# A change to a kernel

A Trainium2 kernel in raw Bass for eight cores. Each change is traced through the code before it is run; then its result is given, and at the end why.

## The inputs

From the reference program:

~~~python
D_MODEL = 1024
BATCH = 1
SEQ = 512
DEPTH = 1
N_MEM = 256
EPS = 1e-6
ATTN_HEADS = 8
ATTN_KV_HEADS = 2
ATTN_HEAD_DIM = 64
WINDOW = 128
ATTN_BLOCK = 128
REL_BUCKETS = 32
REL_MAX_DIST = 128
DN_HEADS = 8
DN_KEY_DIM = 64
DN_VALUE_DIM = 64
DN_CONV = 5
DN_CHUNK = 64
MEM_HEADS = 4
MEM_HEAD_DIM = 128
D_FF = 2816
FFN_CONV = 3
N_BRANCH = 3
ATTN_Q = ATTN_HEADS * ATTN_HEAD_DIM
ATTN_KV = ATTN_KV_HEADS * ATTN_HEAD_DIM
DN_QK = DN_HEADS * DN_KEY_DIM
DN_V = DN_HEADS * DN_VALUE_DIM
MEM_Q = MEM_HEADS * MEM_HEAD_DIM
IN_SPLITS = (ATTN_Q, ATTN_KV, ATTN_KV, DN_QK, DN_QK, DN_V, DN_V, 2 * DN_HEADS, 2 * DN_HEADS, MEM_Q, N_BRANCH * D_MODEL)
D_IN = sum(IN_SPLITS)
kernel_name = "hybrid_gated_swa_deltanet_memory_encoder"
_drawn_inputs = setup_inputs
def setup_inputs(seed: int = 0) -> dict:
    key = jax.random.key(seed)
    ks = jax.random.split(key, 26)
    f32 = jnp.float32
    L = DEPTH
    def nrm(k, shape, scale):
        return jax.random.normal(k, shape, f32) * scale
    def gain(k, shape):
        return 1.0 + 0.05 * jax.random.normal(k, shape, f32)
    dt = jnp.exp(jax.random.uniform(ks[9], (L, 2, DN_HEADS), f32, math.log(1e-3), math.log(1e-1)))
    return {
        "x": nrm(ks[0], (BATCH, SEQ, D_MODEL), 1.0),
        "mem": nrm(ks[1], (BATCH, N_MEM, D_MODEL), 1.0),
        "rel_bias_table": nrm(ks[2], (REL_BUCKETS, ATTN_HEADS), 0.5),
        "norm_mix_g": gain(ks[3], (L, D_MODEL)),
        "w_in": nrm(ks[4], (L, D_MODEL, D_IN), D_MODEL ** -0.5),
        "attn_q_norm_g": gain(ks[5], (L, ATTN_HEAD_DIM)),
        "attn_k_norm_g": gain(ks[6], (L, ATTN_HEAD_DIM)),
        "attn_sink": nrm(ks[7], (L, ATTN_HEADS), 1.0),
        "dn_conv_w": nrm(ks[8], (L, DN_CONV, 2 * DN_QK + DN_V), DN_CONV ** -0.5),
        "dn_a_log": jnp.log(jax.random.uniform(ks[10], (L, 2, DN_HEADS), f32, 1.0, 16.0)),
        "dn_dt_bias": dt + jnp.log(-jnp.expm1(-dt)),
        "dn_out_norm_g": gain(ks[11], (L, DN_VALUE_DIM)),
        "mem_norm_g": gain(ks[12], (L, D_MODEL)),
        "mem_w_kv": nrm(ks[13], (L, D_MODEL, 2 * MEM_Q), D_MODEL ** -0.5),
        "mem_q_norm_g": gain(ks[14], (L, MEM_HEAD_DIM)),
        "mem_k_norm_g": gain(ks[15], (L, MEM_HEAD_DIM)),
        "w_br_attn": nrm(ks[16], (L, ATTN_Q, D_MODEL), ATTN_Q ** -0.5),
        "w_br_dn": nrm(ks[17], (L, DN_V, D_MODEL), DN_V ** -0.5),
        "w_br_mem": nrm(ks[18], (L, MEM_Q, D_MODEL), MEM_Q ** -0.5),
        "w_out": nrm(ks[19], (L, D_MODEL, D_MODEL), D_MODEL ** -0.5),
        "norm_ffn_g": gain(ks[20], (L, D_MODEL)),
        "ffn_w_up": nrm(ks[21], (L, D_MODEL, 2 * D_FF), D_MODEL ** -0.5),
        "ffn_conv_w": nrm(ks[22], (L, FFN_CONV, 2 * D_FF), FFN_CONV ** -0.5),
        "ffn_conv_b": nrm(ks[23], (L, 2 * D_FF), 0.01),
        "ffn_w_down": nrm(ks[24], (L, D_FF, D_MODEL), D_FF ** -0.5),
    }
def setup_inputs(seed=0):
    import zlib
    import numpy as np
    out = dict(_drawn_inputs(seed))
    spreads = {}
    factors = {'attn_q_norm_g': 8.0,
     'attn_k_norm_g': 8.0,
     'attn_sink': 8.0,
     'dn_out_norm_g': 15.179,
     'mem_norm_g': 8.0,
     'mem_q_norm_g': 8.0,
     'mem_k_norm_g': 8.0,
     'ffn_conv_b': 30.087,
     'rel_bias_table': 8.0,
     'norm_ffn_g': 6.062}
    for name, (base, spread) in spreads.items():
        noise = np.random.default_rng([zlib.crc32(name.encode()), seed]).standard_normal(out[name].shape)
        drawn = base * np.exp(spread * noise) if base else spread * noise
        out[name] = __import__('jax').numpy.asarray(drawn.astype(out[name].dtype))
    for name, factor in factors.items():
        out[name] = (out[name] * factor).astype(out[name].dtype)
    return out
~~~

## The kernel

This version passes the check below. Parts that the changes do not touch are left out, as marked.

~~~python
import numpy as np
import concourse.bass as bass
from concourse import mybir
from contextlib import ExitStack
CORES = 8
D, SEQ, P = 1024, 512, 128
KT = D // P
N_MEM = 256
MT = N_MEM // P
D_FF = 2816
EPS = 1e-6
AH, AKV, AD = 8, 2, 64
WINDOW, BUCKETS, MAX_DIST = 128, 32, 128
DH, DK = 8, 64
TAPS, CHUNK = 5, 64
MH, MD = 4, 128
ATTN_Q, ATTN_KV, DN_W, MEM_Q = AH * AD, AKV * AD, DH * DK, MH * MD
C_AQ = 0
C_AKV = C_AQ + ATTN_Q
C_DN = C_AKV + 2 * ATTN_KV
C_DZ = C_DN + 3 * DN_W
C_BA = C_DZ + DN_W
C_MQ = C_BA + 4 * DH
C_GATE = C_MQ + MEM_Q
NEG = -1e30
HB = 4
LEVELS = 6
OWN = SEQ // CORES
T = OWN + 2
HALF = T // 2
HALO = TAPS // 2
PIECE = CHUNK + 2 * HALO
OTHERS = CORES - 1
OWN_W = T + 2 * HALO
XW = 548
BANK_W = XW // 2
CONV_W = BANK_W - 2 * HALO
XT = 5
OWN_COLS = OWN_W
DQ_W = HALF + CHUNK + 2 * HALO + 3
TILES = 5
CW = TILES * P
FREE_COL = CW - CHUNK
SLOTS = 6
KEYS = 2 * P + T
BIAS_N = KEYS + T
X_COL = [0] + [OWN_W + P * t for t in range(XT - 1)]
X_N = [OWN_W] + [P] * (XT - 2) + [XW - OWN_W - P * (XT - 2)]
# ... lines 49 to 54 stand in the diff
WHOLE_FROM, WHOLE_EVERY = 6, 4
def piece_column(j):
    return OWN_W + PIECE * (j - 1)
def places(core):
    ahead = [(OWN * j + 1, 1) for j in range(core + 1, CORES)]
    before = [(OWN * j - 1, 0) for j in range(core)]
    return ahead + before
def slot_tile(s):
    return 0 if s < 2 else s - 1
KEY_GROUPS = ((0, P), (P, T), (P + T, P))
CONST_COLS = {}
# ... lines 66 to 76 left out
    upto, after, incl, strict = [], [], [], []
    use = np.zeros((2, P, SLOTS))
    for s in range(SLOTS):
        back = direction[s][half][:, None] == 1
# ... lines 81 to 99 left out
    own = OWN * core - 1 + n
# ... lines 101 to 104 left out
    key = OWN * core - 1 - WINDOW + np.arange(KEYS)
# ... lines 106 to 129 left out
N_PARAM = PARAM_AT
def product_units(key):
# ... lines 132 to 143 stand in the diff
        return [("mem_w_kv", 2 * i, 2, [(512 * key[1], 512)]) for i in range(4)]
    if kind == "by":
# ... lines 146 to 150 left out
    if kind == "down":
        return [("ffn_w_down", i, 1, [(0, D)]) for i in range(FT)]
# ... lines 153 to 159 stand in the diff
POOL_SCALES = 3
SQUARES = 4
LANE_APART = 7
# ... lines 163 to 169 stand in the diff
    fine, n = pieces(*key), PARTS[key[0]] // 2
    return [fine[i:i + n] for i in range(0, len(fine), n)]
def flat(steps):
    return sum((s if isinstance(s, list) else [s] for s in steps), [])
# ... lines 174 to 179 left out
def lane_stages(slots, apart):
    each = [slot_stages(s) for s in slots]
    length = max(apart * k + len(st) for k, st in enumerate(each))
    return [sum((st[i - apart * k] for k, st in enumerate(each) if 0 <= i - apart * k < len(st)), []) for i in range(length)]
WEIGHTS = {"decs": 0.5, "dec": 0.9, "levw": 0.65, "levy": 1.25, "uw": 1.3, "mn": 1.4, "chain": 1.3, "scanv": 2, "scans": 2, "attn_s": 2.2, "mscore": 1.7,
# ... lines 185 to 206 stand in the diff
    others = halves("gate", 0, 0) + halves("gate", 0, 1) + halves("z")
    attention = [("mkT",), ("qT",), ("aT",), ("mqT",)] + [("bias_keys", i) for i in range(4)] + [("mscore",), ("attn_s", 0), ("attn_m", 0), ("attn_e", 0), ("mscale",), ("attn_d", 0),
# ... lines 209 to 216 left out
    fill = flat(fill)
    lane = lane_stages((2, 3, 4, 5, 0, 1), LANE_APART)
    first = next(i for i, stage in enumerate(lane) if ("mn", 5, 1) in stage) + 1
    for k, st in enumerate([("state0",)] + [("chain", k) for k in range(1, OTHERS)]):
# ... lines 221 to 225 left out
    for st in lane:
# ... lines 227 to 235 left out
    merge, first, second = halves("by", 2, 1), pieces("wout", 0), pieces("wout", 1)
# ... lines 237 to 246 left out
ORDER = walk_order()
G_FIRST, D_FIRST, U_FIRST, NTH, UNITS, LAST_USE, UNIT_DONE = {}, {}, {}, {}, [], [], []
# ... lines 249 to 251 left out
    D_FIRST[STEP] = D_AT
# ... lines 253 to 269 left out
    return sum(ends_unit(o) for o in ORDER[:ORDER.index(step)])
def ring_places(n, *more, units=range(len(UNITS))):
    queue, out, places_ = [(i, None, 0) for i in range(n)], {}, n
# ... lines 273 to 277 left out
        slot, before, nth = queue.pop(0)
# ... lines 279 to 288 left out
RAW_PLACE = ring_places(RAW_N, *zip(RAW_SINCE, RAW_MORE))
# ... lines 290 to 292 left out
for NUMBER, (_, BEFORE, _) in RAW_PLACE.items():
# ... lines 294 to 302 left out
for NUMBER, (_, BEFORE, _) in HI_PLACE.items():
# ... lines 304 to 314 left out
def encoder_layer(nc, W, out, stop=None):
    F, R = mybir.dt.float32, mybir.dt.float32r
    ALU, ACT, AX = mybir.AluOpType, mybir.ActivationFunctionType, mybir.AxisListType
    X = AX.X
    order = ORDER if stop is None else ORDER[:stop]
    n_units = sum(map(ends_unit, order))
    ctx = ExitStack()
    with ctx:
        base = (nc.sbuf_base + 31) // 32 * 32
        end = nc.sbuf_usable_end
        at_end = [0]
        def place(name, shape, offset, dt=F):
            size = int(np.prod(shape[1:])) * 4
            at_end[0] = (offset + size + 31) // 32 * 32
            assert base + offset + size <= end, (name, base + offset + size, end)
            return nc.alloc_sbuf_tensor_at(name, shape, dt, offset=base + offset)
        def after(name, shape, dt=F):
            return place(name, shape, at_end[0], dt)
        def signal(name):
            return ctx.enter_context(nc.semaphore(name))
# ... lines 335 to 340 left out
        hown_hi = after("hown_hi", [P, KT, OWN_COLS], R)
        hown_lo = after("hown_lo", [P, KT, OWN_COLS], R)
# ... lines 343 to 347 left out
        st_a = after("st_a", [P, 16])
        st_d = after("st_d", [P, TILES + 1, DH])
        st_m = after("st_m", [P, 16])
        st_o = after("st_o", [P, DH])
        st_s = after("st_s", [P, 8, 4])
        g_slot = after("g_slot", [P, SLOTS, DH])
        b_slot = after("b_slot", [P, SLOTS, DH])
# ... lines 355 to 360 stand in the diff
        x0 = at_end[0]
        key_squares = place("key_squares", [P, SQUARES, DN_W], late0)
        at_end[0] = x0
        dn_nat = after("dn_nat", [P, 2 * TILES + 1, DN_W])
        l0 = at_end[0]
# ... lines 366 to 368 left out
        xt = place("xt", [P, XT, D], x0)
        hT_hi = place("hT_hi", [P, KT, XW], l0, R)
# ... lines 371 to 382 stand in the diff
        ba = after("ba", [P, TILES, 32])
        sp = after("sp", [P, 2, TILES, 16])
        w_ba = after("w_ba", [P, KT, 4 * DH])
# ... lines 386 to 394 left out
        kk, ku = dec, dec
        nn = after("nn", [P, 4, HB, CHUNK])
# ... lines 397 to 408 stand in the diff
        o1 = after("o1", [P, 2, HB, CHUNK])
        zs = after("zs", [P, DN_W])
# ... lines 411 to 418 left out
        hkey_hi = after("hkey_hi", [P, KT, 2, P], R)
        hkey_lo = after("hkey_lo", [P, KT, 2, P], R)
# ... lines 421 to 428 left out
        y_hi = after("y_hi", [P, 3, 4, T], R)
        y_lo = after("y_lo", [P, 3, 4, T], R)
# ... lines 431 to 436 stand in the diff
        w_hi_more = after("w_hi_more", [P, HI_MORE[0], UNIT], R)
        assert at_end[0] <= room_end
        at_end[0] = here
# ... lines 440 to 444 left out
        xo = place("xo", [T, D], l0)
        g_ffn = after("g_ffn", [T, D])
# ... lines 447 to 460 stand in the diff
        bias_rows = nc.dram_tensor("bias_rows", (AH, BIAS_N), F)
        def const(name, rows=slice(0, P), cols=None):
            c0, n = CONST_COLS[name]
            lo, hi = (0, n) if cols is None else cols
            return cst[rows, c0 + lo:c0 + hi]
# ... lines 466 to 470 left out
        def param(name, i=0, n=1, rows=slice(0, P)):
            return par[rows, PARAM_COLS[name] + i:PARAM_COLS[name] + i + n]
        g_full, d_full = signal("g_full"), signal("d_full")
        g_free = [signal(f"g_free{i}") for i in range(G_N)]
        d_free = [signal(f"d_free{i}") for i in range(D_N)]
# ... lines 476 to 479 left out
        ident_in, gmix_in, params_in, consts_in, mem_in, gmem_in, ba_in, table_in, bias_out, bias_in, xo_in, gffn_in, stored = (signal(n) for n in (
            "ident_in", "gmix_in", "params_in", "consts_in", "mem_in", "gmem_in", "ba_in", "table_in", "bias_out", "bias_in", "xo_in", "gffn_in", "stored"))
        table_ready, ss_made, var_made, sqrt_made, x_scaled, m_scaled, part_hi, hown_made = (signal(n) for n in (
            "table_ready", "ss_made", "var_made", "sqrt_made", "x_scaled", "m_scaled", "part_hi", "hown_made"))
        hkey_made = signal("hkey_made")
        tap_made, dn_silu, ba_rounded, ba_split, sp_made, softplus_made, beta_made, slots_made = (signal(n) for n in (
            "tap_made", "dn_silu", "ba_rounded", "ba_split", "sp_made", "softplus_made", "beta_made", "slots_made"))
        dn_inverse, dn_scaled, a_scaled, mk_scaled, mq_scaled, bias_masked, keys_scaled, keys_squared = (signal(n) for n in (
# ... lines 488 to 493 stand in the diff
        ua_made, conv_made, silu_made, glu_made, y2_in, pads_zero, out_made = (signal(n) for n in (
            "ua_made", "conv_made", "silu_made", "glu_made", "y2_in", "pads_zero", "out_made"))
# ... lines 496 to 499 left out
        for st in ORDER:
# ... lines 501 to 503 left out
            elif st[0] in ("attn_o", "mout", "h2T"):
                HI_AT[st] = hi_count
# ... lines 506 to 511 stand in the diff
            return NTH[st]
        def f_level(s, hb, l):
# ... lines 514 to 541 left out
        def runs_of(src, first, step, n):
            v = src[:, first:first + CHUNK]
            return bass.AP(tensor=v.tensor, offset=v.offset, ap=[v.ap[0], [step, n], [1, CHUNK]])
        def compact(dst, first, n):
            return dst[:, P + CHUNK * (first - 1):P + CHUNK * (first - 1 + n)].rearrange("p (j n) -> p j n", j=n)
        def decay_of(kind, s, hb, rows=slice(0, P)):
# ... lines 548 to 550 left out
        def _(sync):
            ident = CONST_COLS["upto"][0]
            sync.dma_start(xt[:, 0, :], W["xs"][0]).then_inc(x_in[0], 16)
            sync.dma_start(g_mix[:], W["norm_mix_g"].to_broadcast([P, D])).then_inc(gmix_in, 16)
            sync.dma_start(cst[:, 0:ident], W["consts"][:, 0:ident]).then_inc(ident_in, 16)
            for t in range(1, XT):
                sync.dma_start(xt[:, t, :], W["xs"][t]).then_inc(x_in[t], 16)
            sync.dma_start(par[:], W["params"]).then_inc(params_in, 16)
            def load_unit(u):
                slot, before, _ = RAW_PLACE[u]
# ... lines 561 to 563 left out
                elif u in RAW_SINCE:
                    for f in area_fills(RAW_SINCE.index(u)):
                        sync.wait_ge(d_free[f % D_N], f // D_N + 1)
                sync.dma_start(raw_of(u), W["stream"][u]).then_inc(raw_loaded[slot], 16)
            done = min(RAW_N, n_units)
# ... lines 569 to 576 stand in the diff
                    sync.wait_ge(d_free[fx % D_N], fx // D_N + 1)
            sync.dma_start(mx[:], W["mem"].rearrange("(t p) d -> p t d", p=P)).then_inc(mem_in, 16)
            sync.dma_start(g_mem[:], W["mem_norm_g"].to_broadcast([P, D])).then_inc(gmem_in, 16)
            seen = 0
            for st in order:
                if st[0] == "bias_a":
                    f = D_FIRST[st]
                    sync.wait_ge(d_free[f % D_N], f // D_N + 1)
                    sync.dma_start(bias_rows.ap(), bT[0:AH, :]).then_inc(bias_out, 16)
                if st == pieces("mkv", 1)[-1]:
                    sync.wait_ge(bias_out, 16)
                    sync.wait_ge(g_full, G_FIRST[st[1]] + MT)
# ... lines 589 to 609 left out
        def _(pe):
# ... lines 611 to 629 left out
            def transposes(f, sources, perm, rows):
                bank = d_claim(f)
                keep_clock(bank)
                for i, src in enumerate(sources):
                    last = nc.tensor.transpose(bank[:, i * rows:(i + 1) * rows], src, perm)
                last.then_inc(d_full, 1)
# ... lines 636 to 642 left out
            def product_piece(key, i, part_):
# ... lines 644 to 663 left out
                if u in WHOLE:
# ... lines 665 to 669 left out
                    for k in range(nk):
                        if parts > 1 and part_ != k * (parts - 1):
                            continue
                        src = yd[:, k0 + k, :] if kind == "by" else m_[:, k0 + k, :] if kind == "wout" else h2_whole[:, k0 + k, :]
# ... lines 674 to 679 left out
                for k in range(nk):
                    kt = k0 + k
                    for n in range(3):
                        if (3 * k + n) * parts // (3 * nk) != part_:
# ... lines 684 to 699 stand in the diff
                            for b in range(MT):
                                last = mm(banks[b][:, :], x_[:, kt, b * P:(b + 1) * P], w[:, k, :], start=start, stop=stop)
# ... lines 702 to 707 stand in the diff
                            rows, src = T, (h2_hi, h2_lo)[part][:, kt, :]
                        for b in range(f_count):
# ... lines 710 to 712 left out
                elif part_ == parts - 1:
# ... lines 714 to 729 stand in the diff
            def decs(s, hb):
# ... lines 731 to 734 left out
                mm(bank[:, 0:HB * CHUNK], slot_mask("after", s), dec[:, b, 0].rearrange("p h c -> p (h c)"), start=True, stop=True).then_inc(d_full, 1)
            def dec_(s, hb):
                f, t = D_FIRST[st], slot_tile(s)
                banks = [d_claim(f + p) for p in range(2)]
# ... lines 739 to 881 left out
            for st in order:
# ... lines 883 to 913 left out
                        last = nc.tensor.transpose(bank[:, 32 * t:32 * t + 32], baT[:, t * P:(t + 1) * P], const("ident", slice(0, 4 * DH), (0, 4 * DH)))
                    last.then_inc(d_full, 1)
                elif kind == "gates_b":
                    bank = d_claim(f)
                    pe.wait_ge(slots_made, 1)
# ... lines 919 to 925 left out
                    for kind_, mask in enumerate(("upto", "after")):
                        for s in range(SLOTS):
                            o = 8 * SLOTS + (kind_ * SLOTS + s) * 8
                            last = mm(bank[:, o:o + 8], slot_mask(mask, s), g_slot[:, s, :], start=True, stop=True)
# ... lines 930 to 939 stand in the diff
                    for c in range(4):
# ... lines 941 to 1039 left out
                        last = nc.tensor.transpose(bank[:, c * P:(c + 1) * P], o_nat[:, c * P:(c + 1) * P], const("ident"))
# ... lines 1041 to 1054 left out
        def _(act):
            steps = [0]
            copy, activation = nc.scalar.copy, nc.scalar.activation
            def link(ins):
                steps[0] += 1
                ins.then_inc(act_step, 1)
                act.wait_ge(act_step, steps[0])
            def splits(place_):
                for u in SPLITS[place_]:
# ... lines 1064 to 1066 left out
                    copy(hi_of(u), raw_of(u)).then_inc(hi_made, 1)
            def filled(f):
                act.wait_ge(d_full, f + 1)
                return db[f % D_N]
            def g_filled(f):
                act.wait_ge(g_full, f + 1)
                return gb[f % G_N]
# ... lines 1074 to 1076 left out
            def free(ins, f):
                ins.then_inc(d_free[f % D_N], 1)
# ... lines 1079 to 1116 stand in the diff
                    copy(baT[:, 0:P].rearrange("p (h n) -> p h n", h=2), runs_of(banks[0], HALO, HALF, 2))
# ... lines 1118 to 1125 stand in the diff
                    g_done(copy(mq_n[0:T, :], g_filled(fg)[0:T, :]), fg)
                elif kind == "mkv":
# ... lines 1128 to 1131 left out
                elif kind == "gate":
                    _, b, h = key
                    dst = tgd[:, h, :] if b == 2 else tg[:, h, :]
                    if b == 2:
                        for fd in range(D_FIRST[("dec", 1, 1)], D_FIRST[("dec", 1, 1)] + 2):
                            act.wait_ge(d_free[fd % D_N], fd // D_N + 1)
                    if b == 1:
                        fy = G_FIRST[("by", 0, h)]
                        act.wait_ge(g_free[fy % G_N], fy // G_N + 1)
# ... lines 1141 to 1152 left out
            for place_, st in enumerate(order):
# ... lines 1154 to 1163 left out
                elif kind == "mxn":
                    act.wait_ge(mem_in, 16)
                    activation(memsq[:], mx[:, a[0], :], ACT.Square, accum_out=st_x[:, 5 + a[0]:6 + a[0]]).then_inc(ss_made, 1)
                    root(st_x[:, 5 + a[0]:6 + a[0]])
                elif kind == "x":
                    for j in range(2):
                        src = filled(f + j)[:, :].rearrange("p (k n) -> p k n", k=4)[:, :, 0:X_N[a[0]]]
                        copy(hT_hi[:, 4 * j:4 * j + 4, X_COL[a[0]]:X_COL[a[0]] + X_N[a[0]]], src).then_inc(part_hi, 1)
                elif kind == "mx":
                    for j in range(2):
                        src = filled(f + j)[:, :].rearrange("p (k n) -> p k n", k=4)
# ... lines 1175 to 1182 stand in the diff
                    act.wait_ge(sp_made, 1)
# ... lines 1184 to 1278 left out
        def _(dve):
            v = nc.vector
            steps = [0]
            def link(ins):
                steps[0] += 1
                ins.then_inc(dve_step, 1)
                dve.wait_ge(dve_step, steps[0])
# ... lines 1286 to 1291 left out
            def filled(f):
                dve.wait_ge(d_full, f + 1)
                return db[f % D_N]
            def g_filled(f):
                dve.wait_ge(g_full, f + 1)
                return gb[f % G_N]
# ... lines 1298 to 1301 left out
            def free(ins, f):
                ins.then_inc(d_free[f % D_N], 1)
            def wide(ap, n=64):
                return ap.unsqueeze(len(ap.shape)).to_broadcast(list(ap.shape) + [n])
# ... lines 1306 to 1320 left out
            def squares(dst, src, d, room_):
                rows, width = src.shape[0], src.shape[1]
                link(v.tensor_tensor(room_[0:rows, 0:width], src, src, ALU.mult))
                link(v.tensor_reduce(dst, room_[0:rows, 0:width].rearrange("p (h d) -> p h d", d=d), X, ALU.add))
            def low_part(dst, bank, hi, n, scale=None):
                dve.wait_ge(part_hi, n + 1)
                if scale is None:
                    return v.tensor_tensor(dst, bank, hi.bitcast(F), ALU.subtract)
                return v.scalar_tensor_tensor(dst, bank, scale, hi.bitcast(F), ALU.mult, ALU.subtract)
# ... lines 1330 to 1339 stand in the diff
                            if j == 4:
                                ins.then_inc(g_free[(fg + b) % G_N], 1)
                        if j < 4:
                            link(ins)
                elif kind == "by":
                    _, b, h = key
                    fy = g_filled(fg)
                    gate = ("gate", b, h)
# ... lines 1348 to 1350 left out
                    if b == 0:
                        v.scalar_tensor_tensor(m_, t_, 1.0, fy[0:T, :], ALU.add, ALU.mult).then_inc(g_free[fg % G_N], 1)
                    else:
                        v.scalar_tensor_tensor(t_, t_, 1.0, fy[0:T, :], ALU.add, ALU.mult).then_inc(g_free[fg % G_N], 1)
# ... lines 1355 to 1373 left out
            for place_, st in enumerate(order):
# ... lines 1375 to 1388 left out
                elif kind == "mxn":
# ... lines 1390 to 1393 left out
                    v.scalar_tensor_tensor(mx[:, m, :], mx[:, m, :], st_x[:, 5 + m:6 + m], g_mem[:], ALU.mult, ALU.mult).then_inc(m_scaled, 1)
                elif kind == "x":
                    for j in range(2):
                        src = filled(f + j)[:, :].rearrange("p (k n) -> p k n", k=4)[:, :, 0:X_N[a[0]]]
                        at = (slice(None), slice(4 * j, 4 * j + 4), slice(X_COL[a[0]], X_COL[a[0]] + X_N[a[0]]))
                        free(low_part(hT_lo[at], src, hT_hi[at], HI_AT[st] + j), f + j)
                elif kind == "mx":
                    for j in range(2):
# ... lines 1402 to 1408 stand in the diff
                    fb = D_FIRST[("baT",)]
                    evacuated(fb)
                    dt = param("dt", 0, 16).unsqueeze(1).to_broadcast([P, TILES, 16])
                    v.tensor_tensor(sp[:, 0], ba[:, :, 16:32], dt, ALU.add).then_inc(sp_made, 1)
                elif kind == "gates_a":
                    dve.wait_ge(softplus_made, 1)
                    link(v.scalar_tensor_tensor(sp[:, 0], sp[:, 0], 0.0, sp[:, 1], ALU.max, ALU.add))
# ... lines 1416 to 1430 stand in the diff
                        evacuated(D_FIRST[("nat", 0 if j == 0 else 2, t)])
                        n = t if j == 0 else TILES
# ... lines 1433 to 1454 left out
                elif kind == "mknorm":
                    by_root(st_m[:, 0:8], ("mknorm", 1))
                    for m in range(MT):
                        x3 = mkn[:, m, :].rearrange("p (h d) -> p h d", d=MD)
                        ins = v.tensor_tensor(x3, x3, wide(st_m[:, 4 * m:4 * m + 4], MD), ALU.mult)
                    ins.then_inc(mk_scaled, 1)
                elif kind == "anorm":
                    link(v.memset(st_a[:], 1.0))
                    g_evacuated(G_FIRST[("aq",)])
# ... lines 1464 to 1480 stand in the diff
                    squares(st_m[0:T, 8:12], mq_n[0:T, :], MD, tmp)
                    mean(st_m[0:T, 8:12], MD)
                elif kind == "mqnorm2":
                    by_root(st_m[0:T, 8:12], ("mqnorm",), MD ** -0.5)
                    x3 = mq_n[0:T, :].rearrange("p (h d) -> p h d", d=MD)
                    v.tensor_tensor(x3, x3, wide(st_m[0:T, 8:12], MD), ALU.mult).then_inc(mq_scaled, 1)
                elif kind == "attn_s":
# ... lines 1488 to 1490 left out
                    else:
                        dve.wait_ge(d_full, D_FIRST[("attn_p", 0)] + 3)
# ... lines 1493 to 1661 left out
        def _(pool):
# ... lines 1663 to 1665 left out
            def link(ins):
                steps[0] += 1
                ins.then_inc(pool_step, 1)
                pool.wait_ge(pool_step, steps[0])
# ... lines 1670 to 1673 left out
            def wide(ap, n=64):
                return ap.unsqueeze(len(ap.shape)).to_broadcast(list(ap.shape) + [n])
            def four(ap):
                return ap.unsqueeze(1).to_broadcast([ap.shape[0], HB, CHUNK])
            def add_output(s, hb):
                f = D_FIRST[("scanv" if s else "scans", s, hb)]
                pool.wait_ge(d_free[f % D_N], f // D_N + 1)
                dst = heads(o_nat[:, 256 * hb:256 * hb + 256])
                if s == 0:
                    say(g_.tensor_copy(dst, o1[:, hb]), o_added)
# ... lines 1684 to 1689 stand in the diff
                f = D_FIRST[st]
                if kind == "hown":
                    for t in range(2):
                        for j in range(2):
                            fx = D_FIRST[("x", t)] + j
                            pool.wait_ge(d_free[fx % D_N], fx // D_N + 1)
                    g_.tensor_copy(hown_hi[:], hT_hi[:, :, 0:OWN_COLS])
                    say(g_.tensor_copy(hown_lo[:], hT_lo[:, :, 0:OWN_COLS]), hown_made)
                elif kind == "hkey":
                    for t in range(2, XT):
                        for j in range(2):
                            fx = D_FIRST[("x", t)] + j
                            pool.wait_ge(d_free[fx % D_N], fx // D_N + 1)
# ... lines 1703 to 1806 left out
    for u, (name, k0, nk, cols) in enumerate(UNITS):
# ... lines 1808 to 1817 left out
    w_ba = np.asarray(inputs["w_in"])[0, :, C_BA:C_BA + 4 * DH]
# ... lines 1819 to 1828 left out
~~~

## The check

Each version is built for the chip and then run in the instruction-level simulator with its race detector on. The run must end, and the outputs must be finite and agree with the reference within bounds. A version can fail by a data race, a semaphore race, a deadlock, NaN or inf, wrong values, a read of memory that it has not written, or a refusal by the build. The simulator fills memory that was never written with NaN and refuses most reads of bytes that still belong to an earlier tile.

## Change 1, to the kernel above

~~~diff
--- before.py
+++ after.py
@@ -49,6 +49,7 @@
 UP_BLOCKS = 2 * D_FF // 512
 FT = D_FF // P
 UNIT = 1024
+DNS_AT = 43008
 RAW_N, HI_N = 5, 3
 RAW_MORE, HI_MORE = (4, 3, 5), (3, 0, 2)
 UP_SPLIT_EARLY = 5
@@ -132,12 +133,10 @@
     kind = key[0]
     if kind == "dn":
         return [("w_in", 0, KT, [(C_DN + DN_W + key[1] * P, P)])]
-    if kind == "dq":
-        return [("w_in", 0, KT, [(C_DN + key[1] * P, P)])]
     if kind == "akv":
         return [("w_in", 4 * i, 4, [(C_AKV, 2 * ATTN_KV)]) for i in range(2)]
-    if kind in ("aq", "mq", "z"):
-        return [("w_in", 2 * i, 2, [({"aq": C_AQ, "mq": C_MQ, "z": C_DZ}[kind], 512)]) for i in range(4)]
+    if kind in ("aq", "mq", "z", "dq"):
+        return [("w_in", 2 * i, 2, [({"aq": C_AQ, "mq": C_MQ, "z": C_DZ, "dq": C_DN}[kind], 512)]) for i in range(4)]
     if kind == "gate":
         return [("w_in", 2 * i, 2, [(C_GATE + (0, 2, 1)[key[1]] * D + 512 * key[2], 512)]) for i in range(4)]
     if kind == "mkv":
@@ -153,7 +152,7 @@
     return []
 G_N, D_N = 4, 4
 G_FILLS = {"dn": 2, "bap": 2, "akv": 3, "mkv": 2, "down": 1}
-D_FILLS = {"x": 2, "mx": 2, "baT": 1, "gates_b": 1, "nat": 1, "kT": 5, "qT": 1, "bias_a": 1, "aT": 3, "attn_s": 4, "attn_p": 3, "attn_o": 1,
+D_FILLS = {"x": 2, "mx": 2, "baT": 1, "gates_b": 1, "nat": 1, "kT": 5, "qcT": 1, "qT": 1, "bias_a": 1, "aT": 3, "attn_s": 4, "attn_p": 3, "attn_o": 1,
            "mqT": 1, "mkT": 2, "mscore": 2, "mtrans": 2, "mout": 1, "decs": 1, "dec": 2, "levw": 1, "levy": 1, "uw": 1, "mn": 2,
            "chain": 2, "scanv": 1, "scans": 1, "zT": 1, "oT": 1, "mgT": 1, "h2T": 1, "upT": 1}
 PRODUCTS = ("dn", "dq", "bap", "akv", "aq", "mkv", "mq", "z", "gate", "by", "wout", "up", "down")
@@ -163,7 +162,8 @@
 BURST = 12
 KEEP_LAST = 18
 KEEP_CLOCK = {"attn_p": 2, "mtrans": 2, "mkT": 2, "aT": 2, "attn_o": 3, "mout": 3, "zT": 2, "oT": 4}
-PARTS = {kind: 6 for kind in ("aq", "mq", "z", "gate", "by", "mkv")}
+PARTS = dict({kind: 6 for kind in ("aq", "mq", "dq", "z", "gate", "by", "mkv")}, akv=12)
+PIECE_US = {"akv": 7.8}
 def pieces(*key):
     return [("piece", key, i, part) for i in range(max(1, len(product_units(key)))) for part in range(PARTS.get(key[0], 1))]
 def halves(*key):
@@ -185,22 +185,24 @@
            "attn_p": 1.3, "attn_o": 1.5, "mout": 2.5, "mtrans": 0.9, "aT": 2, "mkT": 0.9}
 def weight(st):
     if st[0] == "piece":
-        return 1.3 * G_FILLS.get(st[1][0], 1) / PARTS[st[1][0]]
+        return PIECE_US.get(st[1][0], 1.3 * G_FILLS.get(st[1][0], 1)) / PARTS[st[1][0]]
     return WEIGHTS.get(st[0], 0.4)
 def up_steps(b):
     return [("upT", b), ("upG", b)] if b >= 0 else []
 def walk_order():
     order = [("xn", 0), ("xn", 1), ("x", 0), ("xn", 2), ("x", 1), ("xn", 3), ("x", 2), ("xn", 4), ("x", 3), ("x", 4), ("hown",), ("hkey",)]
+    natural = [("nat", 0, t) for t in range(TILES)]
+    beside = {0: [("ba_w",)] + pieces("bap") + [("bias_a",)], 1: [("baT",)], 2: [("mxn", 0), ("gates_s",)], 3: [("mxn", 1), ("gates_a",)], 4: [("mx", 0)],
+              5: [("mx", 1)] + natural, 6: [("dnnorm", 0)], 7: [("kT",)]}
     for c in range(8):
-        order += pieces("dn", c)
-        order += {0: [("bias_a",)], 2: [("mxn", 0)], 3: [("mxn", 1)], 4: [("mx", 0)], 5: [("mx", 1)]}.get(c, [])
-    natural = [("nat", 0, t) for t in range(TILES)]
-    order += pieces("bap") + pieces("dq", 0) + [("baT",)] + pieces("dq", 1) + natural[:2] + pieces("dq", 2) + natural[2:4] + pieces("dq", 3) + natural[4:]
-    order += [("gates_s",), ("dnnorm", 0)] + pieces("akv") + [("gates_a",), ("kT",)]
+        order += pieces("dn", c) + beside[c]
     others = halves("mkv", 1)
-    small = [("gates_b",)] + [("nat", 1, t) for t in range(TILES)] + [("nat", 2, 0)]
-    big = halves("aq") + halves("mq")
-    fill = sum(([a, b] for a, b in zip(big, small)), []) + big[len(small):len(small) + 4] + [("anorm",)] + big[len(small) + 4:]
+    small = [("gates_b",)] + [("nat", 1, t) for t in range(TILES)]
+    big = halves("aq") + halves("dq")
+    fill = sum(([a, b] for a, b in zip(big, small)), []) + big[len(small):]
+    fill += pieces("akv")[:12] + [("qcT",)] + pieces("akv")[12:16] + [("q_silu",)] + pieces("akv")[16:24] + [("nat", 2, 0)]
+    big = halves("mq")
+    fill += big[:2] + [("anorm",)] + big[2:]
     first = halves("mkv", 0)
     fill += first[0:2] + [("anorm2",)] + first[2:4] + [("mqnorm",)] + first[4:6] + [("mqnorm2",)] + first[6:]
     fill += others[0:1] + [("mknorm", 0)] + others[1:2] + [("mknorm", 1)] + others[2:4] + [("mknorm", 2)] + others[4:5] + [("dnnorm", 1)] + others[5:7] + [("dnnorm2",)] + others[7:]
@@ -355,6 +357,8 @@
         e_gl = after("e_gl", [P, SLOTS, 2, 4])
         e_in = after("e_in", [P, 2, SLOTS, DH])
         akv_n = after("akv_n", [P, 3, 2 * ATTN_KV])
+        slot_back = place("slot_back", [P, SLOTS, DH], at_end[0] - 3072)
+        at_end[0] += 3072 - 192
         late0 = at_end[0]
         mkn = after("mkn", [P, MT, MEM_Q])
         mv = after("mv", [P, MT, MEM_Q])
@@ -371,12 +375,11 @@
         hT_lo = after("hT_lo", [P, KT, XW], R)
         dnc0 = at_end[0]
         dnc = after("dnc", [P, 3, XW])
-        dqc = after("dqc", [P, 4, DQ_W])
-        dns = after("dns", [P, 8, CW])
+        dns = place("dns", [P, 8, CW], l0 + DNS_AT)
         dqs = after("dqs", [P, 4, P])
         early0 = at_end[0]
-        mx = place("mx", [P, MT, D], x0)
-        memsq = after("memsq", [P, D])
+        mx = place("mx", [P, MT, D], x0 + 3 * D * 4)
+        memsq = place("memsq", [P, D], late0)
         at_end[0] = early0
         room = after("room", [P, DN_W])
         baT = after("baT", [4 * DH, CW])
@@ -397,12 +400,13 @@
         nm = after("nm", [P, 4, 2, HB, CHUNK])
         yx = after("yx", [P, 4, 2, HB, CHUNK])
         wx = after("wx", [P, 4, HB, CHUNK])
+        MN = after("MN", [P, OTHERS + 1, 4, 2, CHUNK])
+        mn_end = at_end[0]
+        qT = after("qT", [P, 4, P])
+        S = after("S", [P, 2, 4, DK])
         kt0 = at_end[0]
         kT = after("kT", [P, 4, TILES, P])
-        qT = after("qT", [P, 4, P])
-        MN = after("MN", [P, OTHERS + 1, 4, 2, CHUNK])
-        mn_end = at_end[0]
-        S = after("S", [P, 2, 4, DK])
+        assert kt0 == l0 + DNS_AT + 4 * CW * 4
         at_ = after("at_", [P, 4, HB, CHUNK])
         vn0 = at_end[0]
         vn = after("vn", [P, 2, HB, CHUNK])
@@ -431,6 +435,8 @@
         zT = after("zT", [P, 4, T])
         yd = after("yd", [P, 4, T])
         tg = after("tg", [T, 2, 512])
+        dq_n = place("dq_n", [OWN_W, DN_W], at_end[0] - 4096)
+        dqc = after("dqc", [P, 4, T])
         here = at_end[0]
         raw_more = place("raw_more", [P, RAW_MORE[0], UNIT], bias0)
         w_lo_more = place("w_lo_more", [P, RAW_MORE[0], UNIT], bias0, R)
@@ -447,14 +453,14 @@
         x2 = after("x2", [T, D])
         xn = after("xn", [T, D])
         m_ = after("m_", [P, KT, T])
-        at_end[0] += 2112
         h2_hi = after("h2_hi", [P, KT, T], R)
         h2_lo = after("h2_lo", [P, KT, T], R)
         h2_whole = after("h2_whole", [P, KT, T])
         u_n = after("u_n", [T, 2, 512])
         u_c = after("u_c", [P, 2, 4, OWN])
         act_ = after("act_", [P, FT, OWN])
-        y2 = after("y2", [P, 512])
+        assert at_end[0] <= mn_end - RAW_MORE[1] * UNIT * 4
+        y2 = place("y2", [P, 512], kt0 + 4096)
         scr2 = after("scr2", [T, 2, 512])
         gb = [ctx.enter_context(nc.psum_tensor(f"g_bank{i}", [P, 512], F)) for i in range(G_N)]
         db = [ctx.enter_context(nc.psum_tensor(f"d_bank{i}", [P, 512], F)) for i in range(D_N)]
@@ -488,6 +494,7 @@
             "dn_inverse", "dn_scaled", "a_scaled", "mk_scaled", "mq_scaled", "bias_masked", "keys_scaled", "keys_squared"))
         attn_max, attn_exp, attn_scaled, mem_max, mem_scaled = (signal(n) for n in ("attn_max", "attn_exp", "attn_scaled", "mem_max", "mem_scaled"))
         h2_made = signal("h2_made")
+        q_tap, q_silu = signal("q_tap"), signal("q_silu")
         b_made, em_made, nm_made, kk_made, egl_made, state_made = (signal(n) for n in ("b_made", "em_made", "nm_made", "kk_made", "egl_made", "state_made"))
         vn_made, o_added, o_scaled, m_summed, m_merged, x2_scaled, x2_rooted = (signal(n) for n in (
             "vn_made", "o_added", "o_scaled", "m_summed", "m_merged", "x2_scaled", "x2_rooted"))
@@ -506,6 +513,8 @@
                 hi_count += 1
         def heads(ap):
             return ap.rearrange("p (h d) -> p h d", d=64)
+        def silu_place(c):
+            return dns[:, (c + 4) % 8, :]
         def unit_no(s, hb):
             return 2 * (s % 2) + hb
         def of_nth(st):
@@ -569,8 +578,8 @@
             for u in range(done):
                 load_unit(u)
             sync.dma_start(btab[0:BUCKETS, :], W["rel_bias_table"]).then_inc(table_in, 16)
+            sync.dma_start(w_ba[:], W["w_ba"]).then_inc(ba_in, 16)
             sync.dma_start(cst[:, ident:], W["consts"][:, ident:]).then_inc(consts_in, 16)
-            sync.dma_start(w_ba[:], W["w_ba"]).then_inc(ba_in, 16)
             for t in range(XT):
                 for j in range(2):
                     fx = D_FIRST[("x", t)] + j
@@ -684,16 +693,15 @@
                             continue
                         start, stop = first and k == 0 and n == 0, final and k == nk - 1 and n == 2
                         w, part = ((hi, 0), (hi, 1), (lo, 0))[n]
-                        if kind in ("dn", "dq"):
+                        if kind == "dn":
                             x_ = (hT_hi, hT_lo)[part]
-                            width = BANK_W if kind == "dn" else DQ_W
                             for b in range(f_count):
-                                last = mm(banks[b][:, 0:width], w[:, k, :], x_[:, kt, b * BANK_W:b * BANK_W + width], start=start, stop=stop)
+                                last = mm(banks[b][:, 0:BANK_W], w[:, k, :], x_[:, kt, b * BANK_W:(b + 1) * BANK_W], start=start, stop=stop)
                             continue
                         if kind == "akv":
-                            beside, x_ = (hkey_hi, hkey_lo)[part][:, kt], (hT_hi, hT_lo)[part][:, kt, :]
-                            for b, src in enumerate((beside[:, 0, :], x_[:, HALO:HALO + P], beside[:, 1, :])):
-                                last = mm(banks[b][:, 0:2 * ATTN_KV], src, w[:, k, :], start=start, stop=stop)
+                            beside, x_ = (hkey_hi, hkey_lo)[part][:, kt], (hown_hi, hown_lo)[part][:, kt, :]
+                            for b, src in enumerate((beside[:, 0, :], x_[:, HALO:HALO + T], beside[:, 1, :])):
+                                last = mm(banks[b][0:KEY_GROUPS[b][1], 0:2 * ATTN_KV], src, w[:, k, :], start=start, stop=stop)
                             continue
                         if kind == "mkv":
                             x_ = (memT_hi, memT_lo)[part]
@@ -702,6 +710,8 @@
                             continue
                         if kind in ("aq", "mq", "gate", "z"):
                             rows, src = T, (hown_hi, hown_lo)[part][:, kt, HALO:HALO + T]
+                        elif kind == "dq":
+                            rows, src = OWN_W, (hown_hi, hown_lo)[part][:, kt, :]
                         elif kind == "by":
                             rows, src = T, (y_hi, y_lo)[part][:, key[1], kt, :]
                         else:
@@ -714,16 +724,17 @@
                     last.then_inc(unit_used, 1)
             def ready_for(key):
                 kind = key[0]
-                if kind in ("dn", "dq", "bap", "akv"):
+                if kind in ("dn", "bap", "akv"):
                     if key == ("dn", 0):
                         evacuated(D_FIRST[("x", XT - 1)])
                         evacuated(D_FIRST[("x", XT - 1)] + 1)
                     if kind == "akv":
                         pe.wait_ge(hkey_made, 1)
+                        pe.wait_ge(hown_made, 1)
                 elif kind == "mkv":
                     evacuated(D_FIRST[("mx", MT - 1)])
                     evacuated(D_FIRST[("mx", MT - 1)] + 1)
-                elif kind in ("aq", "mq", "z", "gate"):
+                elif kind in ("aq", "mq", "dq", "z", "gate"):
                     pe.wait_ge(hown_made, 1)
                 elif kind == "by":
                     evacuated((D_FIRST[("attn_o", 1)], D_FIRST[("mout",)], D_FIRST[("oT",)])[key[1]])
@@ -930,10 +941,16 @@
                     last.then_inc(d_full, 1)
                 elif kind == "nat":
                     j, t = a
-                    pe.wait_ge(dn_silu, 4 * j + 4)
+                    if j == 2:
+                        pe.wait_ge(q_silu, 1)
+                    else:
+                        pe.wait_ge(dn_silu, 4 * j + 4)
                     pe.wait_ge(pads_zero, 1)
-                    src = dqs if j == 2 else dns
-                    transposes(f, [src[:, (4 * j + c) % 8, t * P:(t + 1) * P] for c in range(4)], const("ident"), P)
+                    transposes(f, [dqs[:, c, :] if j == 2 else silu_place(4 * j + c)[:, t * P:(t + 1) * P] for c in range(4)], const("ident"), P)
+                elif kind == "qcT":
+                    fq = G_FIRST[("dq",)]
+                    pe.wait_ge(g_free[fq % G_N], fq // G_N + 1)
+                    transposes(f, [dq_n[:, c * P:(c + 1) * P] for c in range(4)], const("ident", slice(0, OWN_W), (0, OWN_W)), OWN_W)
                 elif kind == "kT":
                     pe.wait_ge(dn_scaled, 1)
                     pe.wait_ge(keys_scaled, 1)
@@ -1079,38 +1096,30 @@
             def g_done(ins, f):
                 ins.then_inc(g_free[f % G_N], 1)
             def silu_of(c):
-                if c < 8:
-                    fc = G_FIRST[("dn", c)]
-                    for b in range(2):
-                        act.wait_ge(g_free[(fc + b) % G_N], (fc + b) // G_N + 1)
-                    src = dnc[:, c % 3, :]
-                    activation(dns[:, c, 0:P].rearrange("p (h n) -> p h n", h=2), runs_of(src, 0, HALF, 2), ACT.Silu)
-                    for first, n in ((1, 3), (4, 4)):
-                        ins = activation(compact(dns[:, c, :], first, n), runs_of(src, piece_column(first), PIECE, n), ACT.Silu)
-                    ins.then_inc(dn_silu, 1)
-                else:
-                    fc = G_FIRST[("dq", c - 8)]
-                    act.wait_ge(g_free[fc % G_N], fc // G_N + 1)
-                    activation(dqs[:, c - 8, :].rearrange("p (h n) -> p h n", h=2), runs_of(dqc[:, c - 8, :], 0, HALF, 2), ACT.Silu).then_inc(dn_silu, 1)
+                fc = G_FIRST[("dn", c)]
+                for b in range(2):
+                    act.wait_ge(g_free[(fc + b) % G_N], (fc + b) // G_N + 1)
+                src = dnc[:, c % 3, :]
+                activation(silu_place(c)[:, 0:P].rearrange("p (h n) -> p h n", h=2), runs_of(src, 0, HALF, 2), ACT.Silu)
+                for first, n in ((1, 3), (4, 4)):
+                    ins = activation(compact(silu_place(c), first, n), runs_of(src, piece_column(first), PIECE, n), ACT.Silu)
+                ins.then_inc(dn_silu, 1)
             def product_out(key):
                 kind = key[0]
                 fg = G_FIRST[key]
-                if kind in ("dn", "dq"):
-                    c = key[1] + (8 if kind == "dq" else 0)
-                    if key == ("dn", 0):
+                if kind == "dn":
+                    c = key[1]
+                    if c == 0:
                         act.wait_ge(params_in, 16)
                     wcol = param("conv", HALO * 12 + (c + 4) % 12)
-                    if kind == "dn":
-                        if c >= 3:
-                            act.wait_ge(dn_silu, c - 2)
-                        for b in range(2):
-                            bank = g_filled(fg + b)
-                            activation(dnc[:, c % 3, b * BANK_W:b * BANK_W + CONV_W], bank[:, HALO:HALO + CONV_W], ACT.Identity, scale=wcol).then_inc(tap_made, 1)
-                    else:
-                        activation(dqc[:, key[1], 0:DQ_W - 2 * HALO], g_filled(fg)[:, HALO:DQ_W - HALO], ACT.Identity, scale=wcol).then_inc(tap_made, 1)
+                    if c >= 3:
+                        act.wait_ge(dn_silu, c - 2)
+                    for b in range(2):
+                        bank = g_filled(fg + b)
+                        activation(dnc[:, c % 3, b * BANK_W:b * BANK_W + CONV_W], bank[:, HALO:HALO + CONV_W], ACT.Identity, scale=wcol).then_inc(tap_made, 1)
                     if c:
                         silu_of(c - 1)
-                    if c == 11:
+                    if c == 7:
                         silu_of(c)
                 elif kind == "bap":
                     banks = [g_filled(fg + b)[0:4 * DH, :] for b in range(2)]
@@ -1118,8 +1127,10 @@
                     g_done(copy(compact(baT, 1, 3), runs_of(banks[0], piece_column(1) + HALO, PIECE, 3)), fg)
                     g_done(copy(compact(baT, 4, 4), runs_of(banks[1], piece_column(4) + HALO - BANK_W, PIECE, 4)), fg + 1)
                 elif kind == "akv":
-                    for b in range(3):
-                        g_done(copy(akv_n[:, b, :], g_filled(fg + b)[:, 0:2 * ATTN_KV]), fg + b)
+                    for b, (_, n) in enumerate(KEY_GROUPS):
+                        g_done(copy(akv_n[0:n, b, :], g_filled(fg + b)[0:n, 0:2 * ATTN_KV]), fg + b)
+                elif kind == "dq":
+                    g_done(copy(dq_n[:], g_filled(fg)[0:OWN_W, :]), fg)
                 elif kind == "aq":
                     g_done(copy(aq_n[0:T, :], g_filled(fg)[0:T, :]), fg)
                 elif kind == "mq":
@@ -1175,8 +1186,19 @@
                         copy(memT_hi[:, 4 * j:4 * j + 4, P * a[0]:P * a[0] + P], src).then_inc(part_hi, 1)
                 elif kind == "bias_a":
                     free(copy(bT[0:AH, :], filled(f)[0:AH, 0:BIAS_N]), f)
+                elif kind == "ba_w":
                     act.wait_ge(ba_in, 16)
                     copy(ba_hi[:], w_ba[:]).then_inc(ba_rounded, 1)
+                elif kind == "qcT":
+                    bank = filled(f)
+                    for c in range(4):
+                        activation(dqc[:, c, :], bank[:, c * OWN_W + HALO:c * OWN_W + HALO + T], ACT.Identity, scale=param("conv", HALO * 12 + c)).then_inc(q_tap, 1)
+                elif kind == "q_silu":
+                    fq = D_FIRST[("qcT",)]
+                    act.wait_ge(d_free[fq % D_N], fq // D_N + 1)
+                    act.wait_ge(pads_zero, 1)
+                    src = dqc[:].rearrange("p c (h n) -> p c h n", h=2)
+                    activation(dqs[:].rearrange("p c (h n) -> p c h n", h=2)[:, :, :, 0:HALF], src, ACT.Silu).then_inc(q_silu, 1)
                 elif kind == "baT":
                     free(copy(ba[:].rearrange("p t c -> p (t c)"), filled(f)[:, 0:32 * TILES]), f)
                 elif kind == "gates_s":
@@ -1330,10 +1352,10 @@
             def product_out(key):
                 kind = key[0]
                 fg = G_FIRST[key]
-                if kind in ("dn", "dq"):
-                    c = key[1] + (8 if kind == "dq" else 0)
-                    runs = [(b, dnc[:, c % 3, b * BANK_W:b * BANK_W + CONV_W], CONV_W) for b in range(2)] if kind == "dn" else [(0, dqc[:, key[1], 0:DQ_W - 2 * HALO], DQ_W - 2 * HALO)]
-                    dve.wait_ge(tap_made, 2 * c + 2 if c < 8 else 16 + c - 7)
+                if kind == "dn":
+                    c = key[1]
+                    runs = [(b, dnc[:, c % 3, b * BANK_W:b * BANK_W + CONV_W], CONV_W) for b in range(2)]
+                    dve.wait_ge(tap_made, 2 * c + 2)
                     for j in (0, 1, 3, 4):
                         for b, y, n in runs:
                             ins = v.scalar_tensor_tensor(y, g_filled(fg + b)[:, j:j + n], param("conv", j * 12 + (c + 4) % 12), y, ALU.mult, ALU.add)
@@ -1402,7 +1424,16 @@
                         src = filled(f + j)[:, :].rearrange("p (k n) -> p k n", k=4)
                         at = (slice(None), slice(4 * j, 4 * j + 4), slice(P * a[0], P * a[0] + P))
                         free(low_part(memT_lo[at], src, memT_hi[at], HI_AT[st] + j), f + j)
-                elif kind == "bias_a":
+                elif kind == "qcT":
+                    bank = filled(f)
+                    dve.wait_ge(q_tap, 4)
+                    for j in (0, 1, 3, 4):
+                        for c in range(4):
+                            ins = v.scalar_tensor_tensor(dqc[:, c, :], bank[:, c * OWN_W + j:c * OWN_W + j + T], param("conv", j * 12 + c), dqc[:, c, :], ALU.mult, ALU.add)
+                        if j < 4:
+                            link(ins)
+                    free(ins, f)
+                elif kind == "ba_w":
                     dve.wait_ge(ba_rounded, 1)
                     v.tensor_tensor(ba_lo[:], w_ba[:], ba_hi[:].bitcast(F), ALU.subtract).then_inc(ba_split, 1)
                 elif kind == "gates_s":
@@ -1416,15 +1447,17 @@
                     v.scalar_tensor_tensor(sp[:, 0], sp[:, 0], -1.0, ealog[:].unsqueeze(1).to_broadcast([P, TILES, 16]), ALU.mult, ALU.mult).then_inc(sp_made, 1)
                     dve.wait_ge(sp_made, 2)
                     dve.wait_ge(beta_made, 1)
+                    dve.wait_ge(consts_in, 16)
+                    ahead, back = (const(name).unsqueeze(2).to_broadcast([P, SLOTS, DH]) for name in ("forward", "backward"))
                     for src, dst in ((ba[:, :, 0:16], b_slot), (sp[:, 0], g_slot)):
-                        for s in range(SLOTS):
-                            t = slot_tile(s)
-                            v.tensor_scalar(dst[:, s, :], src[:, t, 0:8], const("forward", cols=(s, s + 1)), None, ALU.mult)
-                        link(v.tensor_copy(st_o[:], src[:, 0, 0:8]))
-                        for s in range(SLOTS):
-                            t = slot_tile(s)
-                            ins = v.scalar_tensor_tensor(dst[:, s, :], src[:, t, 8:16], const("backward", cols=(s, s + 1)), dst[:, s, :], ALU.mult, ALU.add)
-                    ins.then_inc(slots_made, 1)
+                        own, other = src[:, 0:1, :].to_broadcast([P, 2, 16]), src[:, 1:TILES, :]
+                        for first, last, mine in ((0, 2, own), (2, SLOTS, other)):
+                            v.tensor_tensor(dst[:, first:last, :], mine[:, :, 0:8], ahead[:, first:last, :], ALU.mult)
+                            ins = v.tensor_tensor(slot_back[:, first:last, :], mine[:, :, 8:16], back[:, first:last, :], ALU.mult)
+                        link(ins)
+                        ins = v.tensor_tensor(dst[:], dst[:], slot_back[:], ALU.add)
+                        link(ins)
+                    v.tensor_copy(st_o[:], g_slot[:, 0, :]).then_inc(slots_made, 1)
                 elif kind == "dnnorm":
                     j = a[0]
                     for t in range(TILES if j == 0 else 1):
@@ -1464,17 +1497,17 @@
                     for b in range(3):
                         g_evacuated(G_FIRST[("akv",)] + b)
                     squares(st_a[0:T, 0:AH], aq_n[0:T, :], AD, room)
-                    for kg in range(3):
-                        squares(st_a[:, AH + 2 * kg:AH + 2 * kg + 2], akv_n[:, kg, 0:ATTN_KV], AD, room)
+                    for kg, (_, n) in enumerate(KEY_GROUPS):
+                        squares(st_a[0:n, AH + 2 * kg:AH + 2 * kg + 2], akv_n[0:n, kg, 0:ATTN_KV], AD, room)
                     mean(st_a[:, 0:14], AD)
                 elif kind == "anorm2":
                     by_root(st_a[:, 0:14], ("anorm",))
                     link(v.tensor_scalar(st_a[0:T, 0:AH], st_a[0:T, 0:AH], AD ** -0.5, None, ALU.mult))
                     x3 = heads(aq_n[0:T, :])
                     v.tensor_tensor(x3, x3, wide(st_a[0:T, 0:AH]), ALU.mult)
-                    for kg in range(3):
-                        x3 = heads(akv_n[:, kg, 0:ATTN_KV])
-                        ins = v.tensor_tensor(x3, x3, wide(st_a[:, AH + 2 * kg:AH + 2 * kg + 2]), ALU.mult)
+                    for kg, (_, n) in enumerate(KEY_GROUPS):
+                        x3 = heads(akv_n[0:n, kg, 0:ATTN_KV])
+                        ins = v.tensor_tensor(x3, x3, wide(st_a[0:n, AH + 2 * kg:AH + 2 * kg + 2]), ALU.mult)
                     ins.then_inc(a_scaled, 1)
                 elif kind == "mqnorm":
                     g_evacuated(G_FIRST[("mq",)])
@@ -1684,6 +1717,7 @@
                 else:
                     say(g_.tensor_tensor(dst, dst, o1[:, hb], ALU.add), o_added)
             g_.memset(dns[:, :, FREE_COL:CW], 0.0)
+            g_.memset(dqs[:], 0.0)
             say(g_.memset(baT[:, FREE_COL:CW], 0.0), pads_zero)
             for place_, st in enumerate(order):
                 kind, a = st[0], st[1:]
~~~

### Trace

1. Hunks in the diff's order.
- `DNS_AT = 43008` is new. `dq` becomes four units of 512 columns. `D_FILLS` gains `qcT`. `PARTS` gains `dq` 6 and `akv` 12.
- The walk order moves `bap`, `baT`, `gates_s`, `gates_a`, `mxn`, `mx`, `nat 0`, `dnnorm 0` and `kT` beside the `dn` products; `akv`, `dq`, `qcT` and `q_silu` go into `fill`.
- Buffers: `slot_back`, `dns`, `mx`, `memsq`, `MN`, `qT`, `S`, `kT`, `dq_n`, `dqc` and `y2` are placed anew.
- New semaphores: `q_tap`, `q_silu`. The `w_ba` load moves ahead of the remaining constants.
- PE: the `dn`, `akv` and `dq` operands, `ready_for`, `nat`, `qcT`.
- ACT: `silu_of`, `product_out`, `ba_w`, `qcT`, `q_silu`. DVE: `product_out`, `ba_w`, `qcT`, `gates_a`, `anorm`. Pool: a memset of `dqs`.

2. `dq` product. Key `("dq",)` has units i = 0..3, nk = 2, 2*512 = 1024 elements, which equals `UNIT`. `src` is `hown_hi[:, kt, :]`, with OWN_COLS = OWN_W = 66+4 = 70 columns; rows = 70, and the output is 70 by 512 fp32, one 2 KiB bank. `ready_for` waits `hown_made`. ACT copies `[0:OWN_W]` into `dq_n` (70 by 512) and frees the bank. `G_FILLS` has no `dq`, so the default of one fill agrees with one free. DVE does nothing for it, since its old branch now holds only `dn`.

3. `qcT`. PE waits `g_free` of the `dq` fill, which the ACT copy increments on completion. Four transposes read `dq_n[:, c*128:...]`, 70 partitions, with a 70 by 70 identity; each writes 128 by 70 columns, and `bank[:, i*rows:(i+1)*rows]` reaches 280 of 512. ACT writes `dqc[:, c, :]` as 66 columns from c*70+2, each incrementing `q_tap`. DVE waits `q_tap` 4, then for j in 0, 1, 3, 4 reads c*70+j to c*70+j+66; the largest is 210+4+66 = 280. ACT finishes its PSUM reads before DVE starts, so no bank collision between them. The wait of 4 can only be met by all four increments. The link after each j closes the DVE read-after-write.

4. Does the last DVE instruction cover the other c? `free(ins, f)` rests on c = 3, j = 4, on a strict FIFO queue. VectorE's queue is strict FIFO by the Trainium skill's TensorE page, and an older instruction completes before the last's increment in that pipeline. The same form is used in the links of `dn`. `q_silu` waits `d_free`, one fill of this step, so `dqc` is complete.

5. `q_silu`. Source `dqc` as p, 4, 2, 33. Destination `dqs` [128,4,128] as h=2, n=64, first 33. The columns 33..63 of each half stay from Pool's `memset(dqs)`, ordered by `pads_zero`: Pool's `say` on the last memset follows the two earlier memsets, and ACT waits `pads_zero` before writing. Can the last Pool memset complete before the `dqs` memset? The Trainium skill's GPSIMD page states each core starts instruction N+1 after its own share of N, and completion needs all eight cores, so the increment follows the `dqs` memset. `nat 2` waits `q_silu` and `pads_zero`. In the old version the free columns came from computing all 64 positions per half; now they are zero. Those pad positions: the masks that make them inert are in left-out lines. `squares` of zero rows give root of EPS, finite.

6. `dns` placement. `dns` lies at l0+43008, 8*640*4 = 20480 bytes, up to l0+63488. `hT_hi` and `hT_lo` each take 8*548*4 = 17536, so they end at l0+35072; `dnc` 3*548*4 = 6576 ends at l0+41648, padded to 41664 relative to an aligned start. 41664 < 43008, so `dnc` and `dns` are apart. `dqs` follows at l0+63488, 2048 bytes. `kT` begins by the assertion at l0+43008+10240 = l0+53248, and is 4*5*128*4 = 10240 long, ending at l0+63488: it covers the upper half of `dns`, indices 4..7.
`silu_place(c)` = `dns[:, (c+4)%8]`: chunks 0..3 go to indices 4..7, chunks 4..7 to 0..3. So `kT` overlays chunks 0..3, read by `nat 0` (j = 0, places 4..7). `kT` is filled after `dnnorm 0` on normalised `nat 0`, so PE has transposed those; `kT` evacuation waits `d_full` of a later PE fill, and PE matmuls complete in order. Chunks 4..7 (`nat 1`) stay in indices 0..3, l0+43008..53248, where `MN`, `qT` and `S` and others lie; these are written later than `nat 1`, or in left-out lines.

7. What sits at `dns` 0..3? `MN` takes 8*4*2*64*4 = 16384, `qT` 2048, `S` 2048: 20480 bytes ending at l0+53248, so `MN` begins at l0+32768, over `hT_lo`, `dnc` and `dns` 0. `qT` = l0+49152..51200 is `dns` index 2.4..3.2. The `qT` step follows `nat 2`, itself after `nat 1`, as it needs `dnnorm 1`. `MN` over `hT_lo`: `akv` now reads `hown`/`hkey`, not `hT`, so `hT`'s last reader on PE is `dn 7`. `kT` begins past `hT`.

8. `silu` timing. `silu_of(c-1)` runs in product c, and `silu_of(7)` in `dn 7`. `nat 0` waits `dn_silu` 4, and the order puts it after `dn 5`, by which ACT has issued silu 0..4. `dnc` reuse for c >= 3 waits `dn_silu` c-2: c = 7 waits 5, and silu 0..5 was issued. No cycle. `nat 1` waits 8. `pads_zero` writes all `dns` tails before PE reads.

9. `bap` now stands after `dn 0`. `ba_w` precedes it: ACT waits `ba_in`, then DVE splits after `ba_rounded`; `bias_a` follows. ACT's `bap` copy writes `baT`, whose neighbour `mx` now sits at x0+12288, 8192 bytes, to x0+20480; `xt` is x0..x0+20480, so `mx` covers `xt` tiles 3 and 4. `sync` waits all `x` fills freed before loading `mx`, as printed. Those frees also follow the transposes reading `xt`. `dn_nat` starts at x0 with 11 tiles of 2048: `nat 0` writes tiles 0..4, x0..10240 bytes, and `nat 1`'s tiles follow at the earliest from 10240. `mx` starts at 12288; `nat 1` tile 5 ends at 12288 exactly. `nat 1` tiles at x0+12288 onward come in `fill`, after `mx`. PE's `mx` transposes precede `nat 1` in order, and `d_full` covers them. The removed arrangement had `mx` at x0, which `nat 0` would now overwrite.

10. `memsq` at `late0`, 4096 bytes, lies over `mkn` (4096 bytes) and `key_squares` at `late0` too, SQUARES*512*4 = 8192 bytes. `memsq` is written by ACT's Square in `mxn 0` and `mxn 1`. `key_squares` is used by `dnnorm 0`, which follows `mx` 1. Does anything order ACT's `memsq` writes before the squares? `ss_made` and the chain to `m_scaled`, PE's `mx` transposes and DVE's own `mx` evacuations order ACT's writes before later DVE work. If ACT or Pool write `key_squares`, `nat 0` evacuation follows on the printed queue order and `part_hi` waits; the writer line is left out. Two ACT writes to `memsq`, `mxn` 0 then 1, are separated by `root`.

11. `slot_back`, 6*8*4 = 192 bytes, is placed at the end of `akv_n` minus 3072. `akv_n` is 3*256*4 = 3072 bytes, so `slot_back` overlays its first 192 bytes; `place` sets the end to start+192, and adding 2880 restores it. `gates_a` writes `slot_back` at `dn 3`; ACT writes `akv_n` in `fill`, after `bap`, `kT` and so on. Ordering: ACT's `akv` copy waits PE's `g_full` of `akv`; PE's earlier `kT` waits `keys_scaled`, which DVE's `dnnorm 0` increments after `gates_a`. Closed by that chain.

12. `gates_a` operands. `src[:, 0:1, :]` broadcast to [P,2,16], times `ahead[:, 0:2]` of [P,6,8]; `const("forward")` has SLOTS columns by the former slice (s, s+1). Others: `src[:, 1:5]` for slots 2..5, matching `slot_tile`. Within the loop, `link(ins)` waits the last multiply; FIFO order covers the earlier ones. The in-place add follows. The final `v.tensor_copy(st_o, g_slot[:, 0])` comes after a linked add, so `slots_made` means all are finished. `consts_in` is waited. `st_o` was a [P,8] scratch and fits.

13. `akv`: 12 parts and 4*3 = 12 matmuls per unit, so `(3*k+n)*12//12` gives one each. Group 1 now writes T = 66 rows; `anorm` uses `n` rows, `memset(st_a, 1.0)` covers the rest. Old key rows HALO..HALO+128 of `hT` beyond T were unused per `KEY_GROUPS`. In `fill`, `qcT` and `q_silu` sit between `akv` parts; `akv` claims three G banks and `dq` one, `qcT` a D bank. `hkey_made` is far earlier.

14. `aq`, `dq` interleave and G banks: four. `mkv` follows. `fill` puts the 24 `akv` pieces before `mq`; no other G claim needs a held bank. `anorm` comes after `mq`'s first two halves, when `akv` is out.

15. `dq_n` and `dqc` follow `tg`: `dq_n` overlays `tg`'s 4096 bytes with 2048. `gate` later writes `tg`; for b == 1 and others ACT wrote after `dq_n` was read by PE's `qcT`, and `g_full` of a later gate product covers this. `dqc` then starts at `tg` start+2048 and is 4*66*4 = 1056 bytes, inside the upper half of `tg`. Its last reader is ACT's `q_silu`, which PE's `nat 2` waits for ahead of the gate products whose `g_full` the gate write waits for. Was its region hosting earlier data: is it over `hT` or `mx`? The base offset is in left-out lines, so this cannot be totalled.

16. Tail placements: `y2` at `kt0+4096`, 2048 bytes, inside `kT`'s area, which ends before the up/down phase; the assertion guards `act_`'s end. `scr2` follows it. Whether these overlay `w_hi_more` depends on left-out offsets.

17. Weighing. No printed line leads to a failure. The riskiest new access is `kT` over `dns` 4..7, closed by the index rotation and by `kT` following `nat 0` on PE. Residual risk lies in overlays whose offsets are left out. The forecast is that the version passes.

Verdict before the run: it passes the check (chance of passing: 66 in 100).

### Result

The version passed the check. It also gave the right result on a Trainium2 chip.

## Why change 1 passed

A near version failed with a data race:

~~~text
RaceCondition: Single-core race (core 0)
WRITE(mx_84) without proper synchronization with prior op READ(hT_hi_79) which is Pool instruction #8, but this WRITE is only synchronized with Pool instructions through #4. The current op is SDMA packets on HWDGE queue of SP (qSPDynamicHW) engines 0,1,2,3,4,5,6,7,8,9,10,11,12,13,14,15 (#16 on engine 0).
Prior Instruction I-7668 :  PL TensorCopy wait:S[d_free3]>=1 out=[dt.float32r@hown_hi_54_set:[[560, 128], [1, 560]]] in=[dt.float32r@hT_hi_79_set:[[4384, 128], [548, 8], [1, 70]]] 
[cut]
~~~

From that version to this one:

~~~diff
--- before.py
+++ after.py
@@ -379,5 +379,5 @@
         dqs = after("dqs", [P, 4, P])
         early0 = at_end[0]
-        mx = place("mx", [P, MT, D], x0 + 2 * D * 4 + 2 * P * 4 * 8 + 2048)
+        mx = place("mx", [P, MT, D], x0 + 3 * D * 4)
         memsq = place("memsq", [P, D], late0)
         at_end[0] = early0
~~~

One place to break was the DMA into `mx`, as the near version shows. In the printed lines sync holds it only by `sync.wait_ge(d_free[fx % D_N], fx // D_N + 1)` over the `x` fills. Those waits cover the readers of `xt`; they do not cover Pool's `hown` copy, which itself starts after such counts.

The line `mx = place("mx", [P, MT, D], x0 + 3 * D * 4)` puts the 8192 bytes at x0+12288 to x0+20480, over tiles 3 and 4 of `xt`. `dn_nat` takes 11*2048 = 22528 bytes, so `l0`, where `hT_hi` starts, is x0+22528: 2048 bytes clear.

In the near version the offset is 8192+8192+2048 = 18432, so `mx` ran to x0+26624 and covered the first 4096 bytes of each `hT_hi` row. The message names exactly that pair: WRITE(mx_84) against READ(hT_hi_79) by I-7668, synchronized with Pool only through #4 while the reader is #8. The kernel before the change had `mx` at x0 to x0+8192, also below `l0`.

The rule comes from the code and the message: a DMA target may overlay only memory whose last engine readers and writers the waits, or an explicit drain, before the DMA cover.

The trace in hindsight. The forecast was right. Step 9 came nearest: it has `mx` to x0+20480, the waits and `xt`, but never compares that end with `hT_hi` at x0+22528, the margin that the near version lost. Step 17 ranked `kT` over `dns` first.

Step 9, "whose neighbour `mx`", is false: `baT` starts at l0+67584, after `dqs` (to l0+65536) and `room` (2048). Step 9, "which `nat 0` would now overwrite", is false in "now": the earlier kernel already overlapped x0 to x0+8192, and `nat 0` still follows `("mx", 1)`. Step 7, "`dns` 0", is short: `MN` to l0+49152 also covers index 1 and part of 2.

Step 1 is false in that `mxn` and `mx` move: the earlier order already had them after `dn` 2 to 5, at the same places. Step 13, "12 matmuls per unit", is false: 12 is the number of (k, n) pairs, one to a part, and each pair issues three matmuls, one per key group, so a unit has 36. Step 14, "interleave", does not hold between the two: every half of `aq` precedes those of `dq`.

Steps 5, 6, 7, 10, 15 and 16 rest partly on left-out lines; the pass settles their doubts for the simulator.

To carry over. When a change moves a DMA target onto reused SBUF, add up its end in bytes against the next buffer's start, and check that the waits, or an explicit drain, before the DMA cover every reader and writer of what it overlays, Pool copies included.
